# Reordering of layer-1 pooling work against the channel DFT evacuation, and of the first norm transposes against the modulation matmuls

A Trainium2 kernel in raw Bass, reviewed for correctness before it was run.

## The reference

~~~python
import jax, jax.numpy as jnp
from jax import lax
import numpy as np
D_MODEL = 1024
BATCH = 1
SEQ = 512
DEPTH = 2
GRID_W = 64
CTX_LEN = 256
EPS = 1e-6
N_Q_HEADS = 8
N_KV_HEADS = 2
HEAD_DIM = 64
WINDOW = 128
BLOCK = 128
ROPE_BASE = 10000.0
SCONV_DIM = 512
SCONV_WIDTH = 3
POOL_DIM = 512
N_POOL_GROUPS = 4
POOL_GROUP = POOL_DIM // N_POOL_GROUPS
POOL_WINDOWS = (2, 4, 8, 16)
FFT_DIM = 512
N_FFT_GROUPS = 4
FFT_GROUP = FFT_DIM // N_FFT_GROUPS
D_FF = 2816
FFN_CONV_WIDTH = 3
Q_DIM = N_Q_HEADS * HEAD_DIM
KV_DIM = N_KV_HEADS * HEAD_DIM
ATT_IN = Q_DIM + 2 * KV_DIM + 3 * SCONV_DIM
EVEN_SPLITS = (Q_DIM, Q_DIM + KV_DIM, Q_DIM + 2 * KV_DIM, Q_DIM + 2 * KV_DIM + SCONV_DIM, Q_DIM + 2 * KV_DIM + 2 * SCONV_DIM)
MIX_OUT_EVEN = Q_DIM + SCONV_DIM
MIX_IN_ODD = POOL_DIM + FFT_DIM
N_EVEN = (DEPTH + 1) // 2
N_ODD = DEPTH // 2
kernel_name = 'hybrid_swa_sconv_pool_fourier_dit'
def rmsnorm(x, g):
    xf = x.astype(jnp.float32)
    y = xf * lax.rsqrt(jnp.mean(xf * xf, axis=-1, keepdims=True) + EPS)
    return (y * g.astype(jnp.float32)).astype(x.dtype)
def dwconv_centred(u, w):
    k = w.shape[0]
    half = k // 2
    t = u.shape[1]
    up = jnp.pad(u, ((0, 0), (half, k - 1 - half), (0, 0)))
    return sum(up[:, j:j + t] * w[j] for j in range(k))
def _rotate(x, ang):
    f = ang.shape[-1]
    cos = jnp.cos(ang)[:, None, :].astype(x.dtype)
    sin = jnp.sin(ang)[:, None, :].astype(x.dtype)
    x1, x2 = x[..., :f], x[..., f:]
    return jnp.concatenate([x1 * cos - x2 * sin, x2 * cos + x1 * sin], axis=-1)
def rope_2d(x, row, col):
    half = HEAD_DIM // 2
    nf = half // 2
    inv = ROPE_BASE ** (-jnp.arange(nf, dtype=jnp.float32) / nf)
    ang_r = row.astype(jnp.float32)[:, None] * inv
    ang_c = col.astype(jnp.float32)[:, None] * inv
    return jnp.concatenate([_rotate(x[..., :half], ang_r), _rotate(x[..., half:], ang_c)], axis=-1)
def sink_softmax(logits, sink_b):
    m = jnp.maximum(jnp.max(logits, axis=-1, keepdims=True), sink_b)
    e = jnp.exp(logits - m)
    return e / (jnp.sum(e, axis=-1, keepdims=True) + jnp.exp(sink_b - m))
def window_attention(q, k, v, kc, vc, sink):
    b, s = q.shape[:2]
    nb = s // BLOCK
    g = N_Q_HEADS // N_KV_HEADS
    scale = HEAD_DIM ** -0.5
    qb = q.reshape(b, nb, BLOCK, N_KV_HEADS, g, HEAD_DIM)
    def band(t):
        tp = jnp.pad(t, ((0, 0), (BLOCK, BLOCK), (0, 0), (0, 0))).reshape(b, nb + 2, BLOCK, N_KV_HEADS, HEAD_DIM)
        return jnp.concatenate([tp[:, :-2], tp[:, 1:-1], tp[:, 2:]], axis=2)
    kb, vb = band(k), band(v)
    s_win = jnp.einsum('bnqhgd,bnkhd->bnhgqk', qb, kb).astype(jnp.float32) * scale
    qpos = jnp.arange(nb)[:, None] * BLOCK + jnp.arange(BLOCK)[None, :]
    kpos = jnp.arange(nb)[:, None] * BLOCK - BLOCK + jnp.arange(3 * BLOCK)[None, :]
    valid = (jnp.abs(qpos[:, :, None] - kpos[:, None, :]) <= WINDOW) & (kpos[:, None, :] >= 0) & (kpos[:, None, :] < s)
    s_win = jnp.where(valid[None, :, None, None, :, :], s_win, -jnp.inf)
    s_ctx = jnp.einsum('bnqhgd,blhd->bnhgql', qb, kc).astype(jnp.float32) * scale
    sink_b = sink.astype(jnp.float32).reshape(1, 1, N_KV_HEADS, g, 1, 1)
    p = sink_softmax(jnp.concatenate([s_win, s_ctx], axis=-1), sink_b).astype(v.dtype)
    o = (jnp.einsum('bnhgqk,bnkhd->bnqhgd', p[..., :3 * BLOCK], vb)
         + jnp.einsum('bnhgql,blhd->bnqhgd', p[..., 3 * BLOCK:], vc))
    return o.reshape(b, s, Q_DIM)
def context_attention(q, k, v, sink):
    b, l = q.shape[:2]
    g = N_Q_HEADS // N_KV_HEADS
    qg = q.reshape(b, l, N_KV_HEADS, g, HEAD_DIM)
    s = jnp.einsum('blhgd,bmhd->bhglm', qg, k).astype(jnp.float32) * (HEAD_DIM ** -0.5)
    sink_b = sink.astype(jnp.float32).reshape(1, N_KV_HEADS, g, 1, 1)
    p = sink_softmax(s, sink_b).astype(v.dtype)
    o = jnp.einsum('bhglm,bmhd->blhgd', p, v)
    return o.reshape(b, l, Q_DIM)
def even_mixer(hx, hc, w_in, sink, conv_w, w_out, row, col, ctx_out):
    b, s = hx.shape[:2]
    l = hc.shape[1]
    qx, kx, vx, bx, cx, zx = jnp.split(hx @ w_in, EVEN_SPLITS, axis=-1)
    qx = rope_2d(qx.reshape(b, s, N_Q_HEADS, HEAD_DIM), row, col)
    kx = rope_2d(kx.reshape(b, s, N_KV_HEADS, HEAD_DIM), row, col)
    vx = vx.reshape(b, s, N_KV_HEADS, HEAD_DIM)
    if ctx_out:
        qc, kc, vc, bc, cc, zc = jnp.split(hc @ w_in, EVEN_SPLITS, axis=-1)
    else:
        kc, vc = jnp.split(hc @ w_in[:, Q_DIM:Q_DIM + 2 * KV_DIM], 2, axis=-1)
    kc = kc.reshape(b, l, N_KV_HEADS, HEAD_DIM)
    vc = vc.reshape(b, l, N_KV_HEADS, HEAD_DIM)
    ax = window_attention(qx, kx, vx, kc, vc, sink)
    sx = bx * dwconv_centred(cx * zx, conv_w)
    yx = jnp.concatenate([ax, sx], axis=-1) @ w_out
    if not ctx_out:
        return yx, None
    ac = context_attention(qc.reshape(b, l, N_Q_HEADS, HEAD_DIM), kc, vc, sink)
    s_c = bc * dwconv_centred(cc * zc, conv_w)
    yc = jnp.concatenate([ac, s_c], axis=-1) @ w_out
    return yx, yc
def pool_mix(u, w_grp, scale):
    b, t = u.shape[:2]
    uf = u.astype(jnp.float32)
    cs = jnp.pad(jnp.cumsum(uf, axis=1), ((0, 0), (1, 0), (0, 0)))
    pos = jnp.arange(t)
    outs = []
    for gi, w in enumerate(POOL_WINDOWS):
        lo = jnp.clip(pos - w // 2, 0, t)
        hi = jnp.clip(pos + w - w // 2, 0, t)
        sl = slice(gi * POOL_GROUP, (gi + 1) * POOL_GROUP)
        seg = cs[:, :, sl]
        mean = (seg[:, hi] - seg[:, lo]) / (hi - lo).astype(jnp.float32)[:, None]
        outs.append(mean - uf[:, :, sl])
    p = jnp.stack(outs, axis=2).astype(u.dtype)
    y = jnp.einsum('btgc,gcd->btgd', p, w_grp).reshape(b, t, POOL_DIM)
    return y * scale
def fourier_mix(u):
    b, t = u.shape[:2]
    ug = u.astype(jnp.float32).reshape(b, t, N_FFT_GROUPS, FFT_GROUP)
    f = jnp.fft.fftn(ug, axes=(1, 3), norm='ortho').real
    return f.reshape(b, t, FFT_DIM).astype(u.dtype)
def odd_mixer(h, w_in, w_grp, scale, w_out):
    u = h @ w_in
    y = jnp.concatenate([pool_mix(u[..., :POOL_DIM], w_grp, scale), fourier_mix(u[..., POOL_DIM:])], axis=-1)
    return y @ w_out
def conv_ffn(h, w_up, conv_w, w_down):
    gate, val = jnp.split(h @ w_up, 2, axis=-1)
    return (jax.nn.silu(dwconv_centred(gate, conv_w)) * val) @ w_down
def setup_inputs(seed: int = 0) -> dict:
    key = jax.random.key(seed)
    ks = jax.random.split(key, 18)
    def nrm(k, shape, s):
        return jax.random.normal(k, shape, jnp.float32) * s
    return {
        'x': nrm(ks[0], (BATCH, SEQ, D_MODEL), 1.0),
        'c': nrm(ks[1], (BATCH, D_MODEL), 1.0),
        'ctx': nrm(ks[2], (BATCH, CTX_LEN, D_MODEL), 1.0),
        'c_ctx': nrm(ks[3], (D_MODEL,), 1.0),
        'mod_w': nrm(ks[4], (DEPTH, D_MODEL, 6 * D_MODEL), 0.5 * D_MODEL ** -0.5),
        'mod_b': nrm(ks[5], (DEPTH, 6 * D_MODEL), 0.01),
        'norm_g': 1.0 + nrm(ks[6], (DEPTH, 4, D_MODEL), 0.05),
        'att_w_in': nrm(ks[7], (N_EVEN, D_MODEL, ATT_IN), D_MODEL ** -0.5),
        'att_sink': nrm(ks[8], (N_EVEN, N_Q_HEADS), 0.5),
        'sconv_w': nrm(ks[9], (N_EVEN, SCONV_WIDTH, SCONV_DIM), SCONV_WIDTH ** -0.5),
        'att_w_out': nrm(ks[10], (N_EVEN, MIX_OUT_EVEN, D_MODEL), MIX_OUT_EVEN ** -0.5),
        'mix_w_in': nrm(ks[11], (N_ODD, D_MODEL, MIX_IN_ODD), D_MODEL ** -0.5),
        'pool_w_grp': nrm(ks[12], (N_ODD, N_POOL_GROUPS, POOL_GROUP, POOL_GROUP), POOL_GROUP ** -0.5),
        'pool_scale': 1.0 + nrm(ks[13], (N_ODD, POOL_DIM), 0.1),
        'mix_w_out': nrm(ks[14], (N_ODD, MIX_IN_ODD, D_MODEL), MIX_IN_ODD ** -0.5),
        'ffn_w_up': nrm(ks[15], (DEPTH, D_MODEL, 2 * D_FF), D_MODEL ** -0.5),
        'ffn_conv': nrm(ks[16], (DEPTH, FFN_CONV_WIDTH, D_FF), FFN_CONV_WIDTH ** -0.5),
        'ffn_w_down': nrm(ks[17], (DEPTH, D_FF, D_MODEL), D_FF ** -0.5),
    }
def reference(x, c, ctx, c_ctx, mod_w, mod_b, norm_g, att_w_in, att_sink, sconv_w, att_w_out,
              mix_w_in, pool_w_grp, pool_scale, mix_w_out, ffn_w_up, ffn_conv, ffn_w_down):
    s = x.shape[1]
    rows = s // GRID_W
    row = jnp.repeat(jnp.arange(rows), GRID_W)
    col = jnp.tile(jnp.arange(GRID_W), rows)
    silu_c = jax.nn.silu(c)
    silu_cc = jax.nn.silu(c_ctx)
    hctx = ctx
    for i in range(DEPTH):
        even = i % 2 == 0
        ctx_live = any(j % 2 == 0 for j in range(i + 1, DEPTH))
        gains = norm_g[i]
        mod_x = (silu_c @ mod_w[i] + mod_b[i])[:, None, :]
        sh1, sc1, g1, sh2, sc2, g2 = jnp.split(mod_x, 6, axis=-1)
        hx = rmsnorm(x, gains[0]) * (1.0 + sc1) + sh1
        if even or ctx_live:
            mod_c = silu_cc @ mod_w[i] + mod_b[i]
            csh1, csc1, cg1, csh2, csc2, cg2 = jnp.split(mod_c, 6, axis=-1)
            hc = rmsnorm(hctx, gains[0]) * (1.0 + csc1) + csh1
        if even:
            e = i // 2
            yx, yc = even_mixer(hx, hc, att_w_in[e], att_sink[e], sconv_w[e], att_w_out[e], row, col, ctx_live)
        else:
            o = i // 2
            yx = odd_mixer(hx, mix_w_in[o], pool_w_grp[o], pool_scale[o], mix_w_out[o])
            yc = odd_mixer(hc, mix_w_in[o], pool_w_grp[o], pool_scale[o], mix_w_out[o]) if ctx_live else None
        x = x + g1 * rmsnorm(yx, gains[1])
        hx2 = rmsnorm(x, gains[2]) * (1.0 + sc2) + sh2
        x = x + g2 * rmsnorm(conv_ffn(hx2, ffn_w_up[i], ffn_conv[i], ffn_w_down[i]), gains[3])
        if ctx_live:
            hctx = hctx + cg1 * rmsnorm(yc, gains[1])
            hc2 = rmsnorm(hctx, gains[2]) * (1.0 + csc2) + csh2
            hctx = hctx + cg2 * rmsnorm(conv_ffn(hc2, ffn_w_up[i], ffn_conv[i], ffn_w_down[i]), gains[3])
    return x
_drawn_inputs = setup_inputs
def setup_inputs(seed=0):
    import zlib
    import numpy as np
    out = dict(_drawn_inputs(seed))
    spreads = {}
    factors = {'ctx': 11.101, 'mod_b': 2.676, 'att_sink': 64.0, 'pool_scale': 2.689}
    for name, (base, spread) in spreads.items():
        noise = np.random.default_rng([zlib.crc32(name.encode()), seed]).standard_normal(out[name].shape)
        drawn = base * np.exp(spread * noise) if base else spread * noise
        out[name] = __import__('jax').numpy.asarray(drawn.astype(out[name].dtype))
    for name, factor in factors.items():
        out[name] = (out[name] * factor).astype(out[name].dtype)
    return out
~~~

## The kernel before

This version passed the check below.

Parts that the change does not touch are left out, as marked.

~~~python
from contextlib import ExitStack
import numpy as np
import concourse.bass as bass
from concourse import mybir
F32 = mybir.dt.float32
F32R = mybir.dt.float32r
ALU = mybir.AluOpType
ACT = mybir.ActivationFunctionType
P = 128
D = 1024
T = 512
TC = 256
NT = T // P
NTC = TC // P
KT = D // P
DFF = 2816
NJ = DFF // P
NPAIR = NJ // 2
HEADS, KVH, HD = 8, 2, 64
QKV = (HEADS + 2 * KVH) * HD
SCD = 512
EPS = 1e-6
SCALE = HD ** -0.5
MASKED = -1e30
WINDOWS = (2, 4, 8, 16)
GROUPS = (2, 3, 0, 1)
GRID_W = 64
RING = 3
HALF = 1024
MC = 1024
COL_CONV = 64
COL_POOL = COL_CONV + 12
COL_BIAS = COL_POOL + 4
KB = 1024
U_L0 = 13
U_FFN = 3 * NPAIR
# ... lines 37 to 40 left out
def constants():
# ... lines 42 to 57 left out
    edge = np.zeros((4, 16))
    for g, w in enumerate(WINDOWS):
        for n, p in enumerate(list(range(8)) + list(range(T - 8, T))):
            edge[g, n] = w / (min(p + w - w // 2, T) - max(p - w // 2, 0))
    f = np.float32
    return {
        "rope_cos": np.tile(cos, (1, 4)).astype(f), "rope_sin": np.tile(sin, (1, 4)).astype(f),
# ... lines 65 to 84 left out
def attention_jobs():
    fm = [(kind, jj, a) for jj in range(2) for kind in "czb" for a in range(2)]
    jobs = []
    for n, j in enumerate(fm):
        jobs.append(j)
        if n in (4, 8):
# ... lines 91 to 98 left out
JOBS = attention_jobs()
STEPS = 4 * HEADS
PER_STEP = -(-JOBS[-1][2] // STEPS)
# ... lines 102 to 108 left out
def build(nc, x, c, ctx, c_ctx, mod_w, mod_b, norm_g, att_w_in, att_sink, sconv_w, att_w_out, mix_w_in,
# ... lines 110 to 115 left out
    with ctxs:
# ... lines 117 to 178 left out
        macc = at("macc", [P, 7, MC], F32, 158)
        bTh = at("bTh", [P, KT, T], F32R, 138)
        bTl = at("bTl", [P, KT, T], F32R, 154)
        xcsH = at("xcsH", [P, 8, T], F32R, 170)
        xcsL = at("xcsL", [P, 8, T], F32R, 186)
        xTh = at("xTh", [P, 4, T], F32R, 122)
        xTl = at("xTl", [P, 4, T], F32R, 130)
        pu = at("pu", [P, 3, T + 16], F32, 64)
        gate1 = at("gate1", [P, 2, D], F32, 56)
        ps = ctxs.enter_context(nc.psum_tensor("ps", [P, 8, 512], F32))
# ... lines 189 to 192 left out
        def sem(name):
            return ctxs.enter_context(nc.semaphore(name))
# ... lines 195 to 215 left out
        s_vt = sem("vectors_transposed")
        s_cols = sem("columns_ready")
        s_silu = sem("silu_c_ready")
        s_mfu = sem("mfirst_used")
        s_mr = sem("mod_rows_summed")
# ... lines 221 to 279 left out
        s_u = sem("pool_in_ready")
        s_pw = sem("pool_windowed")
        s_pih = sem("pool_high")
        s_pil = sem("pool_low")
        s_ca = sem("chan_dft")
# ... lines 285 to 326 left out
        def split_high(act, h, slot, a, kind, loads, dh=0):
            act.wait_ge(s_raw[slot], loads)
            W(act, s_used, h - 2 + dh)
            nc.scalar.activation(ring_view(wh, h, kind), raw_view(slot, a, kind), ACT.Copy).then_inc(s_hi, 1)
        def split_low(dve, h, slot, a, kind, dh=0):
            dve.wait_ge(s_hi, h + 1 + dh)
# ... lines 333 to 347 left out
        def next_splits(h, with_first):
# ... lines 349 to 351 left out
            return splits
        half_of = {n: 6 + f for f, n in enumerate(n for n, (j, _, _) in enumerate(JOBS) if j[0] != "m")}
        ffn_jobs = {"g0": (0, 1, 2), "d": (3, 4), "v0": (5, 6, 7), "g1": (8, 9, 10), "v1": (11, 12, 13)}
        rows_before = {1: 11, 3: 20}
        GS, DS, VS = 0, 1, 2
# ... lines 357 to 366 left out
        def ffn_split(eng, fn, layer, i, what):
# ... lines 368 to 373 left out
            else:
                split_low(eng, h, slot, int(what[1]), kind, dh)
        def straight_high(act, h):
            if h in plan:
                slot, a, kind, loads = plan[h]
                split_high(act, h, slot, a, kind, loads)
            else:
                layer, idx = (0, h - B_FFN0) if h < B_L1 else (1, h - B_FFN1)
                ffn_split(act, "high", layer, 0, ("g0", "v0", "g1", "v1")[idx])
        def straight_low(dve, h):
            if h in plan:
                slot, a, kind, _ = plan[h]
# ... lines 386 to 409 left out
        def _(sp):
# ... lines 411 to 413 left out
            def cols_unit(slot, w, c0, order=(0, 1)):
                v = w[:, c0:c0 + 256].rearrange("(k p) n -> p k n", p=P)
                load_unit(slot, [(raw[slot][:, a, :].rearrange("p (k n) -> p k n", n=256), v[:, 4 * g:4 * g + 4, :])
                                 for a, g in enumerate(order)])
            w_in, w_out = att_w_in[0], att_w_out[0]
            def first(k):
# ... lines 420 to 515 left out
        def _(pool):
# ... lines 517 to 592 left out
            pool.wait_ge(s_msu, 10 * KT)
            for n, g in enumerate((1, 3)):
                pool.dma_start(gate1[:, n, :], norm_g[1, g:g + 1, :].broadcast_to([P, D])).then_inc(s_gain, 16)
            for e in (2, 3, 4):
                transition(e)
        @block.scalar
        def _(act):
# ... lines 600 to 624 left out
            act.wait_ge(s_vt, 1)
            nc.scalar.activation(siluc[:, :], up[3][:, 0:16], ACT.Silu).then_inc(s_silu, 1)
            def square_x(n):
                act.wait_ge(s_xt[n], 16)
# ... lines 629 to 631 left out
            act.wait_ge(s_mr, 1)
            nc.scalar.activation(mrow[:, 2 * 512:4 * 512], ps[0:2, 6:8, :].rearrange("p b n -> p (b n)"), ACT.Copy).then_inc(s_mra, 1)
            straight_high(act, 0)
            act.wait_ge(s_scl, 2)
            h_tile(0)
            h_tile(1)
            straight_high(act, 1)
            h_tile(2)
            h_tile(3)
            for n in range(NT, NT + NTC):
                square_x(n)
            straight_high(act, 2)
            for n in range(NT, NT + NTC):
                h_tile(n)
            def qk_high(n):
# ... lines 647 to 651 left out
                else:
                    dst = kH[:, :, (n - 8) * P:(n - 7) * P]
                    src = up[n % 2][:, 0:2 * P].rearrange("p (h n) -> p h n", n=P)
                nc.scalar.activation(dst, src, ACT.Copy).then_inc(s_qh, 1)
            def v_high(t):
                last_of(act, s_row, t, 6, 5, 6)
                act.wait_ge(s_init, 5)
                bank = dn[t] if t < 4 else up[t - 2]
                dst = vH[:, t, 64:320].rearrange("p (h n) -> p h n", n=P)[:, :, 0:HD]
                nc.scalar.activation(dst, bank[:, P:2 * P].rearrange("p (h n) -> p h n", n=HD), ACT.Copy).then_inc(s_vh, 1)
            straight_high(act, 3)
            straight_high(act, 4)
            for n in range(4):
                qk_high(n)
            straight_high(act, 5)
            straight_high(act, 6)
            for n in range(4, 8):
                qk_high(n)
            straight_high(act, 7)
            for t in range(6):
                v_high(t)
                if t:
                    qk_high(8 + t - 1)
            qk_high(13)
            straight_high(act, 8)
            nsh = [0]
            for s in range(STEPS + 4):
                for n, (job, _, _) in enumerate(JOBS):
                    if job_end(n) == s - 1 and job[0] != "m":
                        nsh[0] += 1
                        straight_high(act, 6 + nsh[0] + 2)
                if s < STEPS:
                    b, kv, e, w = step_of(s)
# ... lines 685 to 690 left out
                if 2 <= s < STEPS + 2:
# ... lines 692 to 695 left out
                    src = ps[:, 0:2, :].rearrange("p b n -> p (b n)")[:, 0:nb * P].rearrange("p (j n) -> p j n", n=P)
                    nc.scalar.activation(pTh[:, 0:nb, r % 2, :], src, ACT.Copy).then_inc(s_ph, 1)
                for n, (job, _, _) in enumerate(JOBS):
                    if job_end(n) == s and job[0] != "m":
                        kind, jj, a = job
                        if kind == "c":
                            act.wait_ge(s_used, half_of[n] + 1)
                            W(act, s_cv, 2 * (jj - 1) + a + 1)
                            nc.scalar.activation(czb[:, a, 1:T + 1], job_bank[n % 2], ACT.Copy).then_inc(s_jobf, 1)
                        elif kind == "z":
                            act.wait_ge(s_cz, 2 * jj + a + 1)
                            W(act, s_sl, 2 * (jj - 1) + a + 1)
                            f = COL_CONV + 4 + 2 * jj + a
                            nc.scalar.activation(cvt[:, a, :], czb[:, a, 1:T + 1], ACT.Copy, scale=cols[:, f:f + 1]).then_inc(s_cz1, 1)
                        else:
                            act.wait_ge(s_bs, 2 * jj + a + 1)
                            nc.scalar.activation(aTh[:, 4 + 2 * jj + a, :], cvt[:, a, :], ACT.Copy).then_inc(s_sh, 1)
                if s >= 7 and (s - 7) % 4 == 0:
                    o = (s - 7) // 4
                    act.wait_ge(s_pv, 2 * o + 2)
                    b, kv = divmod(o, 2)
                    nc.scalar.activation(aTh[:, 2 * kv:2 * kv + 2, b * P:(b + 1) * P],
                                         pv_bank[o % 2][:, 0:2 * P].rearrange("p (w n) -> p w n", n=P), ACT.Copy).then_inc(s_ah, 1)
                if 1 <= s < STEPS + 1:
                    nk = (keys_of(step_of(s - 1)[0])[1] + 2) * P
                    act.wait_ge(s_inv, s)
                    nc.scalar.activation(prob[:, (s - 1) % 3, 0:nk], prob[:, (s - 1) % 3, 0:nk], ACT.Copy, scale=att[:, s - 1, 3:4]).then_inc(s_pn, 1)
            def square_y(e, t):
                y_wait(act, e, t)
                q = 4 * (e - 1) + t
                square(stat[:, 0, q:q + 1], ys[:, t, :], s_sqy, q + 1)
            def transition(e, splits):
                square_y(e, 0)
                for t in range(NT + 2):
                    if t + 1 < NT:
                        square_y(e, t + 1)
                    if (t, 0) in splits:
                        straight_high(act, splits[t, 0])
                    if t >= 2 and e < 4:
                        h_tile(norm_index(e, t - 2))
                    if (t, 1) in splits:
                        straight_high(act, splits[t, 1])
                    if t < NT and e < 4:
                        act.wait_ge(s_xup, 4 * (e - 1) + t + 1)
# ... lines 740 to 742 left out
            def ffn(layer):
                hb = (B_FFN0, B_FFN1)[layer]
                def centre(i, jj):
# ... lines 746 to 748 left out
                    W(act, s_si, 2 * NPAIR * layer + 2 * i + jj - 1)
                    nc.scalar.activation(conv[:, jj, :], up[jj], ACT.Copy, scale=cw[:, 3 * jj + 1:3 * jj + 2]).then_inc(s_g1, 1)
                def silu(i, jj):
                    act.wait_ge(s_gc, 2 * NPAIR * layer + 2 * i + jj + 1)
                    W(act, s_am, 2 * NPAIR * layer + 2 * i + jj - 1)
                    nc.scalar.activation(sil[:, jj, :], conv[:, jj, :], ACT.Silu).then_inc(s_si, 1)
                def act_high(i, jj):
                    act.wait_ge(s_am, 2 * NPAIR * layer + 2 * i + jj + 1)
                    if not (isinstance(i, int) and i == 0):
                        act.wait_ge(s_used, hb + 6 * i + 1)
                    nc.scalar.activation(actH[:, jj, :], actF[:, jj, :], ACT.Copy).then_inc(s_ahh, 1)
                def turn(i, last=False):
                    zero = isinstance(i, int) and i == 0
                    if not zero:
                        ffn_split(act, "high", layer, i - 1, "d1")
                        act_high(i - 1, 1)
                    centre(i, 0)
                    if not zero:
                        ffn_split(act, "high", layer, i, "v0")
                    silu(i, 0)
                    if not zero:
                        ffn_split(act, "high", layer, i, "g1")
                    ffn_split(act, "high", layer, i, "v1")
                    act_high(i, 0)
                    centre(i, 1)
                    silu(i, 1)
                    if not last:
                        ffn_split(act, "high", layer, i + 1, "g0")
                    ffn_split(act, "high", layer, i, "d0")
                turn(0)
                with act.Fori(1, NPAIR - 1) as i:
                    turn(i)
                turn(NPAIR - 1, last=True)
                ffn_split(act, "high", layer, NPAIR - 1, "d1")
                act_high(NPAIR - 1, 1)
            def y_wait(eng, e, t):
                if e in (1, 3):
                    eng.wait_ge(s_rowf, 3 * NT * (e // 2) + 2 * NT + t + 1)
                else:
                    eng.wait_ge(s_ya, 8 * NPAIR * (e // 2) - 8 + 2 * t + 2)
            for h in range(2 * 9 + 3, B_FFN0):
                straight_high(act, h)
            transition(1, next_splits(B_FFN0, True))
            ffn(0)
            straight_high(act, B_L1)
            transition(2, next_splits(B_L1, False))
            for n in range(4):
                act.wait_ge(s_used, B_L1 + n + 1)
                nc.scalar.activation(xTh[:, n, :], up[n], ACT.Copy).then_inc(s_xh, 1)
                straight_high(act, B_L1 + 3 + n)
            for i, g in enumerate(GROUPS):
                act.wait_ge(s_used, B_L1 + 4 + i + 1)
                act.wait_ge(s_init, 7)
                W(act, s_pw, i)
                nc.scalar.activation(pu[:, 0, 8:T + 8], up[i], ACT.Copy).then_inc(s_u, 1)
                straight_high(act, B_L1 + 7 + i)
                act.wait_ge(s_pw, i + 1)
                nc.scalar.activation(bTh[:, g, :], pu[:, 2 if g % 2 == 0 else 1, 0:T], ACT.Copy).then_inc(s_pih, 1)
            for n in range(16):
                tt, g = divmod(n, 4)
                last_of(act, s_ca, n, 16, B_L1 + 8)
                dst = xcsH[:, :, g * P:(g + 1) * P].rearrange("p (s t) n -> p s t n", s=2)[:, :, tt, :]
                nc.scalar.activation(dst, dn[n % 4][:, 0:256].rearrange("p (s n) -> p s n", n=P), ACT.Copy).then_inc(s_cah, 1)
            straight_high(act, B_L1 + 11)
            for i, g in enumerate(GROUPS):
                last_of(act, s_pg, i, 4, B_L1 + 9)
                W(act, s_pgl, i - 1)
                ch.link(nc.scalar.activation(hf[:, g % 2, :, :].rearrange("p k n -> p (k n)"), up[i], ACT.Copy, scale=cols[:, COL_POOL + g:COL_POOL + g + 1]))
                nc.scalar.activation(bTh[:, g, :], hf[:, g % 2, :, :].rearrange("p k n -> p (k n)"), ACT.Copy).then_inc(s_pgh, 1)
            straight_high(act, B_L1 + 12)
            for ck in range(2):
                straight_high(act, B_L1 + 13 + 2 * ck)
                for g in range(4):
                    last_of(act, s_td, g, 4, B_L1 + 11 + 2 * ck, 3 * ck)
                    nc.scalar.activation(bTh[:, 4 + g, ck * 256:(ck + 1) * 256], dn[g][:, 0:256], ACT.Copy).then_inc(s_tdh, 1)
                straight_high(act, B_L1 + 14 + 2 * ck)
            for h in range(B_L1 + 17, B_FFN1):
                straight_high(act, h)
            transition(3, next_splits(B_FFN1, True))
            ffn(1)
            transition(4, {})
        @block.vector
        def _(dve):
            ch = Chain(dve, s_vc)
            dve.wait_ge(s_vt, 4)
            nc.vector.tensor_copy(bcol[:, :], up[0][:, COL_BIAS:COL_BIAS + 16])
            ch.link(nc.vector.tensor_copy(cols[:, :], up[0][:, 0:96]))
            for l in range(2):
                nc.vector.tensor_copy(convc[:, l, :, :].rearrange("p j w -> p w j"),
                                      up[1 + l][:, 0:3 * NJ].rearrange("p (w j) -> p w j", w=3)).then_inc(s_cols, 1)
            def xn(n, dst, src):
                dve.wait_ge(s_rsx, n + 1)
                nc.vector.tensor_scalar(dst, src, stat[:, 5, n:n + 1], None, ALU.mult).then_inc(s_xn, 1)
            def h_low(n, b):
                dve.wait_ge(s_hh, 2 * n + b + 1)
                nc.vector.tensor_sub(norm_dst(1, n)[:, 4 * b:4 * b + 4, :], hf[:, b, :, :],
                                     norm_dst(0, n)[:, 4 * b:4 * b + 4, :].bitcast(F32)).then_inc(s_hl, 1)
            for n in range(NT):
                xn(n, norm_src(n), norm_src(n))
            dve.wait_ge(s_mr, 1)
            nc.vector.tensor_copy(mrow[:, 0:2 * 512], ps[0:2, 4:6, :].rearrange("p b n -> p (b n)")).then_inc(s_mrb, 1)
            dve.wait_ge(s_mrt, 1)
            ch.link(nc.vector.tensor_copy(modc[:, :, :], dn[0][:, 0:32].rearrange("p (k v) -> p k v", v=2)))
            for v in range(2):
                nc.vector.tensor_tensor(shf[:, 4 * v, :], modc[:, 0:KT, v], bcol[:, 0:KT], ALU.add)
                ch.link(nc.vector.tensor_tensor(scl[:, 4 * v, :], modc[:, KT:2 * KT, v], bcol[:, KT:2 * KT], ALU.add))
                nc.vector.scalar_tensor_tensor(out=scl[:, 4 * v, :], in0=scl[:, 4 * v, :], scalar=1.0, in1=cols[:, 0:KT],
                                               op0=ALU.add, op1=ALU.mult).then_inc(s_scl, 1)
            straight_low(dve, 0)
            def h_right(n):
                dve.wait_ge(s_tr, 2 * n + 2)
                W(dve, s_hl, 2 * n)
                for k in range(4):
                    ins = nc.vector.tensor_scalar(hf[:, 1, k, :], norm_bank(n, 1)[:, k * P:(k + 1) * P],
# ... lines 863 to 865 left out
            for n in range(NT):
# ... lines 867 to 869 left out
                if n == 1:
                    straight_low(dve, 1)
            for n in range(NT, NT + NTC):
                xn(n, norm_src(n), norm_src(n))
            straight_low(dve, 2)
            rp = lambda ap: ap.rearrange("p (h r f) -> p h r f", r=2, f=16)
            def rope(n, bank, t, width):
# ... lines 877 to 907 left out
            for n in range(4):
                rope_q(n)
                if n < NTC:
                    for b in range(2):
                        h_low(NT + n, b)
            straight_low(dve, 3)
            straight_low(dve, 4)
            for n in range(4):
                qk_low(n)
            straight_low(dve, 5)
            for n in range(4, 8):
                rope_q(n)
            straight_low(dve, 6)
            for n in range(4, 8):
                qk_low(n)
# ... lines 923 to 938 left out
            qk_low(13)
            straight_low(dve, 7)
            straight_low(dve, 8)
            nc.vector.memset(czb[:, :, 0:1], 0.0)
            ch.link(nc.vector.memset(czb[:, :, T + 1:T + 2], 0.0))
# ... lines 944 to 961 left out
            for s in range(STEPS + 4):
# ... lines 963 to 974 left out
                if 1 <= s < STEPS + 1:
# ... lines 976 to 978 left out
                    nc.vector.reciprocal(att[:, r, 3:4], att[:, r, 0:1]).then_inc(s_inv, 1)
                for n, (job, _, _) in enumerate(JOBS):
                    if job_end(n) == s - 1 and job[0] != "m":
                        nsl[0] += 1
                        straight_low(dve, 6 + nsl[0] + 2)
                for n, (job, _, _) in enumerate(JOBS):
                    if job_end(n) == s:
                        kind, jj, a = job
# ... lines 987 to 996 left out
                if 2 <= s < STEPS + 2:
# ... lines 998 to 1001 left out
                    nc.vector.tensor_sub(pTl[:, 0:nb, r % 2, :], src, pTh[:, 0:nb, r % 2, :].bitcast(F32)).then_inc(s_pl, 1)
                for n, (job, _, _) in enumerate(JOBS):
                    if job_end(n) == s:
                        kind, jj, a = job
# ... lines 1006 to 1037 left out
            def transition(e, pieces, splits):
                pieces(0)
                for t in range(NT + 3):
# ... lines 1041 to 1046 left out
                    if (t, 0) in splits:
                        straight_low(dve, splits[t, 0])
                    if 1 <= t <= NT and e < 4:
                        norm_x(e, t - 1)
                    if 2 <= t < NT + 2 and e < 4:
                        h_low(norm_index(e, t - 2), 0)
                    if (t, 1) in splits:
                        straight_low(dve, splits[t, 1])
            def out_projection(e, h0):
                for u in range(2):
                    straight_low(dve, h0 + 3 + 2 * u)
                    for t in range(NT):
                        last_of(dve, s_row, t, NT, h0 + 2 * u + 1, rows_before[e] + 3 * u)
                        nc.vector.tensor_copy(ys[:, t, 256 * u:256 * (u + 1)], dn[t][:, 0:256]).then_inc(s_rowf, 1)
                    if (e, u) == (1, 0):
                        for a in range(2):
                            fin(4 + a, up[3 - a], "scale", a, (1, 2 * KT))
                    straight_low(dve, h0 + 4 + 2 * u)
                straight_low(dve, h0 + 7)
                def piece(t):
                    last_of(dve, s_row, t, NT, h0 + 7, rows_before[e] + 6)
# ... lines 1068 to 1122 left out
                                jobs("d", p // 3)
                            if p == 3:
                                ffn_split(dve, "low", layer, i, "v0")
                        ffn_split(dve, "low", layer, i, "g1")
                    ffn_split(dve, "low", layer, i, "v1")
                    if jobs:
                        jobs("v0")
                    gated(i, 0)
                    act_low(i, 0)
                    if jobs:
                        jobs("g1")
                    other_taps(i, 1)
                    if not last:
                        ffn_split(dve, "low", layer, i + 1, "g0")
                    ffn_split(dve, "low", layer, i, "d0")
                    if jobs:
                        jobs("v1")
                turn(0)
                turn(1)
                ch.loop(2, NPAIR - 1, 2, turn)
                if layer == 0:
                    kinds = {0: ("shift", 2), 1: ("scale", (2, 4 * KT)), 2: ("gate", gate1[:, 0, :]),
                             3: ("shift", 3), 4: ("scale", (3, 6 * KT)), 5: ("gate", gate1[:, 1, :]), 6: ("gate", gate)}
                    def jobs(what, only=None):
                        for n in ffn_jobs[what] if only is None else ffn_jobs[what][only:only + 1]:
                            m, hh = divmod(n, 2)
                            k, where = kinds[m]
                            if k == "gate":
                                dve.wait_ge(s_gain, 16 * 3)
                            fin(6 + n, dn[3], k, hh, where)
                    turn(NPAIR - 1, jobs=jobs, last=True)
                else:
                    turn(NPAIR - 1, last=True)
                i = NPAIR - 1
                ffn_split(dve, "low", layer, i, "d1")
                gated(i, 1)
                act_low(i, 1)
                def piece(t):
                    add_piece(i, 2 * t)
                    add_piece(i, 2 * t + 1)
                return piece
            piece = ffn(0)
            straight_low(dve, B_L1)
            transition(2, piece, next_splits(B_L1, False))
            nc.vector.memset(pu[:, 0, 0:8], 0.0).then_inc(s_init, 1)
            nc.vector.memset(pu[:, 0, T + 8:T + 16], 0.0).then_inc(s_init, 1)
            for n in range(4):
                dve.wait_ge(s_xh, n + 1)
                nc.vector.tensor_sub(xTl[:, n, :], up[n], xTh[:, n, :].bitcast(F32)).then_inc(s_xl, 1)
                straight_low(dve, B_L1 + 3 + n)
            for i, g in enumerate(GROUPS):
                w = WINDOWS[g]
                dve.wait_ge(s_u, i + 1)
                dve.wait_ge(s_init, 7)
                W(dve, s_pil, i)
                src, length, span, n = pu[:, 0, :], T + 16, 1, 0
                while span < w:
                    length -= span
                    dst = pu[:, 1 + n % 2, :]
                    ch.link(nc.vector.tensor_tensor(dst[:, 0:length], src[:, 0:length], src[:, span:span + length], ALU.add))
                    src, span, n = dst, 2 * span, n + 1
                o = 8 - w // 2
                nc.vector.tensor_tensor(src[:, o:o + 8], src[:, o:o + 8], edge[:, g, 0:8], ALU.mult)
                ch.link(nc.vector.tensor_tensor(src[:, o + T - 8:o + T], src[:, o + T - 8:o + T], edge[:, g, 8:16], ALU.mult))
                nc.vector.scalar_tensor_tensor(out=pu[:, 1 + n % 2, 0:T], in0=src[:, o:o + T], scalar=1.0 / w, in1=pu[:, 0, 8:T + 8],
                                               op0=ALU.mult, op1=ALU.subtract).then_inc(s_pw, 1)
                dve.wait_ge(s_pih, i + 1)
                nc.vector.tensor_sub(bTl[:, g, :], pu[:, 1 + n % 2, 0:T], bTh[:, g, :].bitcast(F32)).then_inc(s_pil, 1)
                straight_low(dve, B_L1 + 7 + i)
            for n in range(16):
                tt, g = divmod(n, 4)
                dve.wait_ge(s_cah, n + 1)
                d_ = lambda z: z[:, :, g * P:(g + 1) * P].rearrange("p (s t) n -> p s t n", s=2)[:, :, tt, :]
                nc.vector.tensor_sub(d_(xcsL), dn[n % 4][:, 0:256].rearrange("p (s n) -> p s n", n=P), d_(xcsH).bitcast(F32)).then_inc(s_cal, 1)
            straight_low(dve, B_L1 + 11)
            for i, g in enumerate(GROUPS):
                dve.wait_ge(s_pgh, i + 1)
                nc.vector.tensor_sub(bTl[:, g, :], hf[:, g % 2, :, :].rearrange("p k n -> p (k n)"), bTh[:, g, :].bitcast(F32)).then_inc(s_pgl, 1)
            straight_low(dve, B_L1 + 12)
            for ck in range(2):
                straight_low(dve, B_L1 + 13 + 2 * ck)
                for g in range(4):
                    dve.wait_ge(s_tdh, 4 * ck + g + 1)
                    nc.vector.tensor_sub(bTl[:, 4 + g, ck * 256:(ck + 1) * 256], dn[g][:, 0:256],
                                         bTh[:, 4 + g, ck * 256:(ck + 1) * 256].bitcast(F32)).then_inc(s_tdl, 1)
                straight_low(dve, B_L1 + 14 + 2 * ck)
            piece = out_projection(3, B_L1 + 14)
            transition(3, piece, next_splits(B_FFN1, True))
            piece = ffn(1)
            transition(4, piece, {})
        @block.tensor
        def _(pe):
            def three(dst, ah, al, bh, bl, start, stop):
                nc.tensor.matmul(dst, ah, bh, start=start, stop=False)
                nc.tensor.matmul(dst, ah, bl, start=False, stop=False)
                return nc.tensor.matmul(dst, al, bh, start=False, stop=stop)
            def norm_transposes(n):
                pe.wait_ge(s_xn, n + 1)
                if n >= 2:
                    for b in range(2):
                        h_done(pe, n - 2, b)
                for b in range(2):
                    for k in range(4):
                        ins = nc.tensor.transpose(norm_bank(n, b)[:, k * P:(k + 1) * P],
                                                  norm_src(n)[:, (4 * b + k) * P:(4 * b + k + 1) * P], ident[:, :])
                    ins.then_inc(s_tr, 1)
            pe.wait_ge(s_cvec, 16 * 3)
            nc.tensor.transpose(up[3][:, 0:16], cvec[:, :], ident[0:16, 0:16]).then_inc(s_vt, 1)
            pe.wait_ge(s_silu, 1)
            sc = siluc[:, :].rearrange("p (v k) -> p k v", v=2)
            for k in range(KT):
                pe.wait_ge(s_first[k % 4], 16 * (k // 4 + 1))
                for n in range(4):
                    ins = nc.tensor.matmul(dn[n][0:2, :], sc[:, k, :], mfirst[:, k % 4, n * 512:(n + 1) * 512], start=(k == 0), stop=(k == KT - 1))
                ins.then_inc(s_mr if k == KT - 1 else s_mfu, 1)
                if k == 0:
                    pe.wait_ge(s_vecs, 16 * 4)
                    nc.tensor.transpose(up[0][:, 0:96], vecs[0:96, :], ident[0:96, 0:96]).then_inc(s_vt, 1)
                    pe.wait_ge(s_vecf, 16 * 2)
                    for l in range(2):
                        nc.tensor.transpose(up[1 + l][:, 0:3 * NJ], vecf[0:3 * NJ, l, :], ident[0:3 * NJ, 0:3 * NJ]).then_inc(s_vt, 1)
                if k == 4:
                    pe.wait_ge(s_silu, 1)
                    pe.wait_ge(s_cols, 2)
                    norm_transposes(0)
                if k == 5:
                    norm_transposes(1)
            pe.wait_ge(s_mrb, 1)
            pe.wait_ge(s_mra, 1)
            for k in range(16):
                ins = nc.tensor.transpose(dn[0][:, 2 * k:2 * k + 2], mrow[:, k * P:(k + 1) * P], ident[0:2, 0:2])
            ins.then_inc(s_mrt, 1)
            for n in range(2, NT):
                norm_transposes(n)
            def stat_qkv(which):
                def f(r, k):
                    z, zc = ((hTh, hcTh), (hTl, hcTl))[which]
                    return z[:, k, r * P:(r + 1) * P] if r < 4 else zc[:, k, (r - 4) * P:(r - 3) * P]
                return f
            def qk_transposes(n):
                pe.wait_ge(s_rope, n + 1)
                W(pe, s_ql, n - 1) if n >= 2 else h_done(pe, NT + NTC - 1, 1)
                for h in range(4 if n < 8 else 2):
                    ins = nc.tensor.transpose(up[n % 2][:, h * P:(h + 1) * P], qd[:, n % 4, h, :], ident[:, :])
                ins.then_inc(s_qt, 1)
            banks6 = dn + up[2:4]
            for u in range(3):
                for a in range(2):
                    def before(r, u=u, a=a):
                        if a == 0:
                            if u == 0:
                                pe.wait_ge(s_hl, 2 * (r + 1))
                                if r == 0:
                                    pe.wait_ge(s_scl, 2)
                            elif r < 4:
                                pe.wait_ge(s_rope, 4 * (u - 1) + r + 1)
                            else:
                                pe.wait_ge(s_hl, 12)
                        elif u == 2 and r >= 2:
                            qk_transposes(8 + r - 2)
                    tm_half_ins(pe, three, half_view, 2 * u + a, 4 if u < 2 else 6, a, stat_qkv(0), stat_qkv(1), banks6, before, s_row, s_used, s_lo, wh, wl)
                    if (u, a) == (0, 0):
                        for n in range(NT, NT + NTC):
                            norm_transposes(n)
                    if u and a == 0:
                        for n in range(4 * (u - 1), 4 * u):
                            qk_transposes(n)
            for n in range(12, 14):
                qk_transposes(n)
            atoms = [(n, i) for n, (j, lo, hi) in enumerate(JOBS) for i in range(hi - lo)]
            def atom(n, i):
                kind, jj, a = JOBS[n][0]
                total = JOBS[n][2] - JOBS[n][1]
                if i == 0:
                    if n < 2:
                        pe.wait_ge(s_vl, 6)
                        pe.wait_ge(s_rope, 14)
                    else:
                        job_free(n - 2)
                if kind == "m":
                    if i == 0:
                        pe.wait_ge(s_msu, 8 * (jj - 1))
                        nc.tensor.matmul(job_bank[n % 2], ones[:, :], (macc1 if jj == 3 else macc0)[:, a * 512:(a + 1) * 512], start=True, stop=True).then_inc(s_msum, 1)
# ... lines 1306 to 1377 left out
            for s in range(STEPS + 3):
                if s < STEPS:
                    scores(s)
                mine = atoms[PER_STEP * s:PER_STEP * (s + 1)]
                cut = next((n for n, (j, i) in enumerate(mine) if i == 0), len(mine))
                for n, i in mine[:cut]:
                    atom(n, i)
# ... lines 1385 to 1426 left out
            def transition(e, h0):
                for t in range(3):
                    norm_transposes(norm_index(e, t))
                for part in range(2):
                    cols = slice(256 * part, 256 * part + 256)
                    pe.wait_ge(s_hl, 2 * norm_index(e, 2 * part + 1) + 2)
                    for n in range(3):
# ... lines 1434 to 1438 left out
                        if part == 0 and n == 0:
                            norm_transposes(norm_index(e, 3))
                        if part == 1:
                            ins.then_inc(s_used, 1)
# ... lines 1443 to 1446 left out
            def ffn(layer):
# ... lines 1448 to 1503 left out
                def turn(i, jobs=False):
                    def half(what):
                        for n, _ in enumerate(up_half(i, what)):
                            if jobs:
                                job(ffn_jobs[what][n])
# ... lines 1509 to 1548 left out
            pe.wait_ge(s_lo, h + 1)
            for i, g in enumerate(GROUPS):
                pe.wait_ge(s_pil, i + 1)
                pe.wait_ge(s_u, i + 1)
                ins = three(up[i], wh[:, h % RING, g * P:(g + 1) * P], wl[:, h % RING, g * P:(g + 1) * P], bTh[:, g, :], bTl[:, g, :], True, True)
                ins.then_inc(s_pg if i < 3 else s_used, 1)
            for ck in range(2):
                for a in range(2):
# ... lines 1557 to 1559 left out
                    tm_half_ins(pe, three, half_view, B_L1 + 10 + 2 * ck + a, 4, a,
                                lambda r, k: xcsH[:, k, r * P:(r + 1) * P], lambda r, k: xcsL[:, k, r * P:(r + 1) * P],
                                dn, before, s_td, s_used, s_lo, wh, wl, first=lambda: pe.wait_ge(s_cal, 16))
            out_projection(3, B_L1 + 14, bTh, bTl, tuple(range(8)))
            transition(3, B_FFN1)
            ffn(1)
# ... lines 1566 to 1581 left out
_INS = ["x", "c", "ctx", "c_ctx", "mod_w", "mod_b", "norm_g", "att_w_in", "att_sink", "sconv_w", "att_w_out",
        "mix_w_in", "pool_w_grp", "pool_scale", "mix_w_out", "ffn_w_up", "ffn_conv", "ffn_w_down"]
def kernel(**inputs):
# ... lines 1585 to 1589 left out
    for name, a in {**given, **constants()}.items():
        arrays[f"in_{name}"] = a
        args[name] = nc.dram_tensor(f"in_{name}", a.shape, mybir.dt.from_np(a.dtype), kind="ExternalInput").ap()
    args["out"] = nc.dram_tensor("out", (1, T, D), F32, kind="ExternalOutput").ap()
# ... lines 1594 to 1596 left out
~~~

## The change

The fourth pooling group's window sums and high/low split move behind the sixteen channel-DFT evacuations on the scalar and vector engines. The tensor engine can then stream the channel DFT without waiting for pooling arithmetic that is needed only later. The weight split of half `B_L1 + 10` moves with that group. At the start of the kernel, the first two norm transposes leave the modulation accumulation loop, so the loop no longer stops for row statistics. The first now runs while the modulation rows are copied out of PSUM, and the second runs with the remaining ones.

~~~diff
--- before.py
+++ after.py
@@ -795,21 +795,26 @@
             for n in range(4):
                 act.wait_ge(s_used, B_L1 + n + 1)
                 nc.scalar.activation(xTh[:, n, :], up[n], ACT.Copy).then_inc(s_xh, 1)
                 straight_high(act, B_L1 + 3 + n)
+            def pool_high(i, g):
+                act.wait_ge(s_pw, i + 1)
+                nc.scalar.activation(bTh[:, g, :], pu[:, 2 if g % 2 == 0 else 1, 0:T], ACT.Copy).then_inc(s_pih, 1)
             for i, g in enumerate(GROUPS):
                 act.wait_ge(s_used, B_L1 + 4 + i + 1)
                 act.wait_ge(s_init, 7)
                 W(act, s_pw, i)
                 nc.scalar.activation(pu[:, 0, 8:T + 8], up[i], ACT.Copy).then_inc(s_u, 1)
-                straight_high(act, B_L1 + 7 + i)
-                act.wait_ge(s_pw, i + 1)
-                nc.scalar.activation(bTh[:, g, :], pu[:, 2 if g % 2 == 0 else 1, 0:T], ACT.Copy).then_inc(s_pih, 1)
+                if i < 3:
+                    straight_high(act, B_L1 + 7 + i)
+                    pool_high(i, g)
             for n in range(16):
                 tt, g = divmod(n, 4)
                 last_of(act, s_ca, n, 16, B_L1 + 8)
                 dst = xcsH[:, :, g * P:(g + 1) * P].rearrange("p (s t) n -> p s t n", s=2)[:, :, tt, :]
                 nc.scalar.activation(dst, dn[n % 4][:, 0:256].rearrange("p (s n) -> p s n", n=P), ACT.Copy).then_inc(s_cah, 1)
+            straight_high(act, B_L1 + 10)
+            pool_high(3, GROUPS[3])
             straight_high(act, B_L1 + 11)
             for i, g in enumerate(GROUPS):
                 last_of(act, s_pg, i, 4, B_L1 + 9)
                 W(act, s_pgl, i - 1)
@@ -1169,9 +1174,9 @@
             for n in range(4):
                 dve.wait_ge(s_xh, n + 1)
                 nc.vector.tensor_sub(xTl[:, n, :], up[n], xTh[:, n, :].bitcast(F32)).then_inc(s_xl, 1)
                 straight_low(dve, B_L1 + 3 + n)
-            for i, g in enumerate(GROUPS):
+            def windows(i, g):
                 w = WINDOWS[g]
                 dve.wait_ge(s_u, i + 1)
                 dve.wait_ge(s_init, 7)
                 W(dve, s_pil, i)
@@ -1187,14 +1192,18 @@
                 nc.vector.scalar_tensor_tensor(out=pu[:, 1 + n % 2, 0:T], in0=src[:, o:o + T], scalar=1.0 / w, in1=pu[:, 0, 8:T + 8],
                                                op0=ALU.mult, op1=ALU.subtract).then_inc(s_pw, 1)
                 dve.wait_ge(s_pih, i + 1)
                 nc.vector.tensor_sub(bTl[:, g, :], pu[:, 1 + n % 2, 0:T], bTh[:, g, :].bitcast(F32)).then_inc(s_pil, 1)
+            for i in range(3):
+                windows(i, GROUPS[i])
                 straight_low(dve, B_L1 + 7 + i)
             for n in range(16):
                 tt, g = divmod(n, 4)
                 dve.wait_ge(s_cah, n + 1)
                 d_ = lambda z: z[:, :, g * P:(g + 1) * P].rearrange("p (s t) n -> p s t n", s=2)[:, :, tt, :]
                 nc.vector.tensor_sub(d_(xcsL), dn[n % 4][:, 0:256].rearrange("p (s n) -> p s n", n=P), d_(xcsH).bitcast(F32)).then_inc(s_cal, 1)
+            windows(3, GROUPS[3])
+            straight_low(dve, B_L1 + 10)
             straight_low(dve, B_L1 + 11)
             for i, g in enumerate(GROUPS):
                 dve.wait_ge(s_pgh, i + 1)
                 nc.vector.tensor_sub(bTl[:, g, :], hf[:, g % 2, :, :].rearrange("p k n -> p (k n)"), bTh[:, g, :].bitcast(F32)).then_inc(s_pgl, 1)
@@ -1240,20 +1249,16 @@
                     nc.tensor.transpose(up[0][:, 0:96], vecs[0:96, :], ident[0:96, 0:96]).then_inc(s_vt, 1)
                     pe.wait_ge(s_vecf, 16 * 2)
                     for l in range(2):
                         nc.tensor.transpose(up[1 + l][:, 0:3 * NJ], vecf[0:3 * NJ, l, :], ident[0:3 * NJ, 0:3 * NJ]).then_inc(s_vt, 1)
-                if k == 4:
-                    pe.wait_ge(s_silu, 1)
-                    pe.wait_ge(s_cols, 2)
-                    norm_transposes(0)
-                if k == 5:
-                    norm_transposes(1)
+            pe.wait_ge(s_cols, 2)
+            norm_transposes(0)
             pe.wait_ge(s_mrb, 1)
             pe.wait_ge(s_mra, 1)
             for k in range(16):
                 ins = nc.tensor.transpose(dn[0][:, 2 * k:2 * k + 2], mrow[:, k * P:(k + 1) * P], ident[0:2, 0:2])
             ins.then_inc(s_mrt, 1)
-            for n in range(2, NT):
+            for n in range(1, NT):
                 norm_transposes(n)
             def stat_qkv(which):
                 def f(r, k):
                     z, zc = ((hTh, hcTh), (hTl, hcTl))[which]
~~~

## The check

The check is the build for the chip, then a run in the instruction-level simulator with its race detector on. The run must end, and the outputs must be finite and agree with the reference within bounds. The ways it can end:

A. it passes
B. a data race: two accesses to the same memory (SBUF, PSUM or DRAM) that nothing orders, a PSUM bank conflict among them
C. a semaphore race: a wait that different increments can meet, or an increment or clear that is not ordered with a wait and can change what the wait sees
D. deadlock or hang: instructions wait on each other for ever, whether the build finds the cycle, the simulator stops, or the run times out
E. NaN or inf turns up in an output or on the way
F. wrong values: finite, but they differ from the reference by more than the check allows
G. a read of memory that was never written or still holds another tile's data, or an access out of bounds
H. the build refuses the kernel: no space, an operand or instruction that the hardware rules do not allow, or a check of the builder such as low-precision accumulation
I. the chip stops the program with an error

## The review, before the run

B below stands for `B_L1`.

**Deadlock around the moved pooling group (highest risk).** ACT now runs:
- for i = 0..2: u copy, `straight_high` of B+7..B+9, `pool_high(i)`
- the u copy for i = 3
- sixteen `xcsH` copies
- high B+10, `pool_high(3)`, high B+11

DVE runs:
- windows 0..2 with lows B+7..B+9
- sixteen `xcsL` subtractions
- `windows(3)`, low B+10, low B+11

`windows(3)` needs `s_u` 4, which ACT increments before the DFT copies. It raises `s_pw` to 4 and then waits for `s_pih` 4. ACT's `pool_high(3)` waits for `s_pw` 4. Before that, ACT has only high B+10, which needs its raw load and `s_used >= B+8`. The last DFT copy already waited through `last_of(..., 16, B_L1 + 8)`, so `s_used` is at least B+9. There is no cycle.

**What the tensor engine needs in between.** Pool-in half B+7 needs its low, produced after `windows(0)`. The channel DFT, half B+8, needs its low, produced after `windows(1)`. The DFT's bank recycling needs `s_cal`, which no longer sits behind `windows(3)`. The group matmuls, half B+9, need its low, issued before the `xcsL` loop, and then `s_pil` 1..4. These waits concern work emitted earlier on both engines, or `windows(3)`, which does not depend on the group matmuls.

**Weight ring.** Highs and lows are still emitted in the order 7, 8, 9, 10, 11, so counts on `s_hi` and `s_lo` keep their meaning. Slot (B+10)%3 last held B+7, and the `s_used` wait covers its release. The raw load for B+10 can depend only on earlier lows, all issued before `windows(3)`.

**`pu`.** ACT overwrites `pu[:, 0]` for i = 3 after `W(act, s_pw, i)`, that is, after three finished windows. DVE starts the fourth after `W(dve, s_pil, i)` = 3, and `s_pih` 3 was already consumed. The group with w = 4 (g = 1) ends in `pu[:, 1]`, which is the buffer `pool_high` reads for odd g.

`pu` now stays live during the DFT copies. It occupies 64 to about 70.2 KiB, `xcsH` 170–186, `xcsL` 186–202 and `gate1` 56–64. None overlap.

**Old contents under `xcsH` and `xcsL`.** ACT still waits for `s_used >= B+8` in the i = 3 u copy, so all tensor-engine reads up to and including the input projection are finished. DVE inherits that order through `s_cah`.

**`bTh`/`bTl` and `up`.** Group matmuls 0..2 may now run before group 3 is split. They write `up[0..2]`, already released by `s_u`. Group 3 writes a different `g` slice of `bTh` and `bTl`. The later overwrite with scaled results waits for `s_pg` or `s_used`. The DFT uses `dn` banks, so no new bank sharing arises.

**First norm transposes.** `up[3]` was read under `s_silu`, which the tensor engine still awaits before the loop. `up[0..2]` are covered by `pe.wait_ge(s_cols, 2)`. Transpose 0 needs `s_xn` 1, which DVE produces before it waits for `s_mr`. The `mrow` transposes still wait for `s_mrb` and `s_mra` before reusing `dn[0]`. Tiles 2 and 3 still wait for `h_done(n-2)`. That needs `s_scl`, which follows `s_mrt`, and `s_mrt` is issued earlier. `s_tr` still counts tiles in order 0, 1, 2, 3, so DVE's `2 * n + 2` waits hold. Taking transposes out of the open accumulation is harmless, since they went to other banks.

**Chain and scoping.** `ch.link` calls are still emitted in program order. `windows` has its own local `n`, `src` and `span`, and the later loops set their own.

**Numerics, shapes, initialisation.** Operations and operands are identical. `s_init` 7 is still awaited before the padded `pu` rows are used.

The place deserving least trust is the omitted tensor-engine code for the channel DFT. A wait there on `s_pil` 4 or on low B+10 would now hang. The old order gives no reason for such a wait, and the visible group loop takes `s_pil` itself.

A 0.88, B 0.04, C 0.01, D 0.04, E 0.005, F 0.01, G 0.01, H 0.004, I 0.001.

Forecast: A.

## The result

The version passed the check.

## Which parts matter

Each of these was run through the same check:

- the change without its part at lines 804 to 806 (from `straight_high(act, B_L1 + 7 + i)`) of the kernel before: deadlocked ("DeadlockException: Deadlock detected! / simulate(): machine quiescent with 76 timeline(s) still parked — deadlock: /   core 0 I-1174: parked on SemWait { wait: SyncWait { sync_type: semaphore, id: 146, ant_name: Some("y_squares"), wait_mode: sem_ge_imm, wait_value: Some(9), wait_reg: None }, receive_overhead_ns: 35 }")
- the change without its part at lines 1244 to 1255 (from `if k == 4:`) of the kernel before: passed the check

## Why

**The moved fourth pooling group.** The two engines' instruction lists move together.

- On the scalar engine, the fourth trip of the `GROUPS` loop now copies `up[3]` into `pu[:, 0]` and increments `s_u`. It then goes straight to the sixteen `xcsH` copies, each of which increments `s_cah`. Only after them come `straight_high(act, B_L1 + 10)` and `pool_high(3, GROUPS[3])`, which waits for `s_pw` 4.
- On the vector engine, `windows(0)` to `windows(2)` come first, then sixteen `dve.wait_ge(s_cah, n + 1)` subtractions. `windows(3, GROUPS[3])` follows: it raises `s_pw` to 4 and waits for `s_pih` 4.

`windows(3)` needs `s_u` 4, which the scalar engine posts before the copies. `pool_high(3)` needs `s_pw` 4, which the vector engine posts before its wait on `s_pih`. Each of these waits points to an increment that the other engine posts without first needing the waiter's next step.

**What the run with a part left out decides.** With the old lines kept at 804 to 806, the scalar engine waits for `s_pw` 4 inside the fourth trip, before its first `s_cah` increment. The calls added after the copies are a separate part of the change and come later than this stop. The vector engine stands at `dve.wait_ge(s_cah, n + 1)` for the first copy, before `windows(3)`, the only place that raises `s_pw` to 4. Each needs the other to move first.

That run deadlocked. The message shows a wait on "y_squares" for 9. `square_y` passes `q + 1` with `s_sqy`, where `q = 4 * (e - 1) + t`. If `s_sqy` is the semaphore named "y_squares" (its declaration is in omitted lines), 9 fits the first square of `transition(3)`, far behind the scalar engine's stop. The line then names a downstream waiter. The cycle itself is read from the code.

The opposite slip is moving the scalar engine's part and leaving `windows(3)` ahead of the `xcsL` loop. The vector engine would then wait for `s_pih` 4 while the channel DFT needs its `dn` banks back through `s_cal`. That should hang too, but it was not run, and the bank waits are in omitted lines.

**Weight halves.** Both engines still emit highs and lows as 7, 8, 9, 10, 11 above `B_L1`. `split_low` waits on a bare count (`s_hi` at `h + 1`), so a swapped order of highs could let a low run before its own high is written (not run). High `B_L1 + 10` needs `s_used` at `B_L1 + 8`, which the fourth `u` copy has already awaited.

**`pu` over its longer life.** `W(act, s_pw, i)` keeps the fourth `u` copy behind three finished windows. `W(dve, s_pil, i)` and the earlier `s_pih` waits protect the two work rows. `GROUPS[3]` is 1, with window 4: two doublings leave `src` in `pu[:, 2]`, and the result goes to `pu[:, 1]`. `pool_high` reads row 1 for odd `g`.

**The group matmuls.** Each takes its own `pe.wait_ge(s_pil, i + 1)` and `pe.wait_ge(s_u, i + 1)`, so the first three may run before the fourth group is split.

**The norm transposes.** `pe.wait_ge(s_cols, 2)` covers the reads of `up[0]` to `up[2]`. The `s_silu` wait before the loop covers `up[3]`, so the dropped second wait was redundant. `s_xn` 1 is posted before the vector engine waits for `s_mr`.

Leaving this part out also passed, so the pooling move does not depend on it, and both orders of the transposes pass the check. Moving tile 2 ahead of the `mrow` transposes would likely hang, since its `h_done` depends on `s_scl` and so on `s_mrt` (not run).

**Not settled.** The runs do not show whether either move saves time, nor which of the omitted tensor-engine waits carry the channel DFT.

## On a chip

The PSUM skill page says that two engines touching one bank and 32-partition quadrant at once raise an error on the chip, and that colliding reads return wrong data. The visible code puts the overlapping work in different banks or behind semaphores, but `norm_bank` and the channel-DFT waits are in omitted lines. Nothing shown covers a run on a chip or its timing.

## The review in hindsight

The forecast was right. The deciding step was writing out the two engines' new lists side by side and checking that `windows(3)` raises `s_pw` to 4 after `s_u` 4, which is posted before the DFT copies, and that `pool_high(3)` waits for that `s_pw` 4. The run that kept the old lines 804 to 806 deadlocked, and the code puts the stop at this coupling.

The review argued from the printed code that the final order is free of a cycle, but it did not say that the vector move needs the scalar move. Asking what happens when only the vector list moves would have shown that from the printed code: `s_pw` 4 ahead of `s_cah` 1 on one engine, and the reverse on the other.

Its doubt about an omitted `s_pil` 4 wait in the channel DFT was reasonable. Such a wait would have hung, and the pass shows there is none that does. Its remark that the raw load for `B_L1 + 10` "can depend only on earlier lows" rested on lines not printed; the run bears out that the load arrives.

## What to carry to other kernels

When work is moved past a loop on one engine, list every engine that exchanges semaphores with that work and check whether its part must move too. Here, moving the vector engine's half while the scalar engine kept its old wait inside the loop deadlocked. A reported parked wait can lie far downstream of the cycle, so look for the earliest pair of waits that block each other. Where halves are tracked by a bare count, check that the order of emission stays the same on both sides.
